# A change to a kernel

A Trainium2 kernel in raw Bass. Each change is traced through the code before it is run; then its result is given, and at the end why.

## The inputs

From the reference program:

~~~python
D_MODEL = 1024
BATCH = 1
SEQ = 1024
DEPTH = 1
DEC_BATCH = 8
DEC_SEQ = 4
PAST_LEN = 4096
PAGE_SIZE = 128
POOL_WINDOWS = (2, 4, 8, 16)
N_POOL_GROUPS = len(POOL_WINDOWS)
POOL_WIDTH = D_MODEL // 2
POOL_GROUP = POOL_WIDTH // N_POOL_GROUPS
POOL_HIST = max(POOL_WINDOWS) - 1
ATTN_GROUPS = ((128, 1), (512, 4), (2048, 16))
N_ATTN_GROUPS = len(ATTN_GROUPS)
HEAD_DIM = 64
HEADS_PER_GROUP = D_MODEL // 256
GROUP_WIDTH = HEADS_PER_GROUP * HEAD_DIM
ROPE_THETA = 10000.0
QB = 128
D_FF = 11 * D_MODEL // 4
CONV_W = 3
RMS_EPS = 1e-6
GATE_OFF = POOL_WIDTH + 3 * N_ATTN_GROUPS * GROUP_WIDTH
IN_WIDTH = GATE_OFF + 2 * D_MODEL
kernel_name = 'hybrid_pool_dilated_attn_convffn_step'
_drawn_inputs = setup_inputs
def setup_inputs(seed: int = 0) -> dict:
    key = jax.random.key(seed)
    ks = iter(jax.random.split(key, 32))
    def nrm(shape, scale):
        return scale * jax.random.normal(next(ks), shape, jnp.float32)
    wb = [min(w, PAST_LEN) for w, _ in ATTN_GROUPS]
    kvs = (DEPTH, DEC_BATCH)
    hd = (HEADS_PER_GROUP, HEAD_DIM)
    return {
        'x_prompt': nrm((BATCH, SEQ, D_MODEL), 1.0),
        'x_sample': nrm((DEC_BATCH, DEC_SEQ, D_MODEL), 1.0),
        'state_pool': nrm((DEPTH, DEC_BATCH, POOL_HIST, POOL_WIDTH), 1.0),
        'cache_k_w128': nrm(kvs + (wb[0],) + hd, 1.0),
        'cache_v_w128': nrm(kvs + (wb[0],) + hd, 1.0),
        'cache_k_w512': nrm(kvs + (wb[1],) + hd, 1.0),
        'cache_v_w512': nrm(kvs + (wb[1],) + hd, 1.0),
        'cache_k_w2048': nrm(kvs + (wb[2],) + hd, 1.0),
        'cache_v_w2048': nrm(kvs + (wb[2],) + hd, 1.0),
        'state_ffn_conv': nrm((DEPTH, DEC_BATCH, CONV_W - 1, 2 * D_FF), 1.0),
        'norm_mix_pre': 1.0 + nrm((DEPTH, D_MODEL), 0.05),
        'norm_mix_post': 1.0 + nrm((DEPTH, D_MODEL), 0.05),
        'norm_ffn_pre': 1.0 + nrm((DEPTH, D_MODEL), 0.05),
        'norm_ffn_post': 1.0 + nrm((DEPTH, D_MODEL), 0.05),
        'w_in': nrm((DEPTH, D_MODEL, IN_WIDTH), D_MODEL ** -0.5),
        'b_gate': nrm((DEPTH, 2 * D_MODEL), 0.1),
        'pool_w': nrm((DEPTH, N_POOL_GROUPS, POOL_GROUP, POOL_GROUP), POOL_GROUP ** -0.5),
        'pool_scale': 1.0 + nrm((DEPTH, POOL_WIDTH), 0.1),
        'w_branch_pool': nrm((DEPTH, POOL_WIDTH, D_MODEL), POOL_WIDTH ** -0.5),
        'w_branch_attn': nrm((DEPTH, GROUP_WIDTH, D_MODEL), GROUP_WIDTH ** -0.5),
        'w_out': nrm((DEPTH, D_MODEL, D_MODEL), D_MODEL ** -0.5),
        'ffn_w_up': nrm((DEPTH, D_MODEL, 2 * D_FF), D_MODEL ** -0.5),
        'ffn_conv_w': nrm((DEPTH, CONV_W, 2 * D_FF), CONV_W ** -0.5),
        'ffn_conv_b': nrm((DEPTH, 2 * D_FF), 0.02),
        'ffn_w_down': nrm((DEPTH, D_FF, D_MODEL), D_FF ** -0.5),
    }
def setup_inputs(seed=0):
    import zlib
    import numpy as np
    out = dict(_drawn_inputs(seed))
    spreads = {}
    factors = {'ffn_conv_b': 3.542}
    for name, (base, spread) in spreads.items():
        noise = np.random.default_rng([zlib.crc32(name.encode()), seed]).standard_normal(out[name].shape)
        drawn = base * np.exp(spread * noise) if base else spread * noise
        out[name] = __import__('jax').numpy.asarray(drawn.astype(out[name].dtype))
    for name, factor in factors.items():
        out[name] = (out[name] * factor).astype(out[name].dtype)
    return out
~~~

## The kernel

This version passes the check below. Parts that the changes do not touch are left out, as marked.

~~~python
from contextlib import ExitStack
import numpy as np
import concourse.bass as bass
from concourse import mybir
F32 = mybir.dt.float32
F32R = mybir.dt.float32r
ALU = mybir.AluOpType
ACT = mybir.ActivationFunctionType
AX_X = mybir.AxisListType.X
P = 128
D = 1024
KC = D // P
TP = 1024
NB, NT = 8, 4
TS = NB * NT
T = TP + TS
PAST = 4096
NH, DH = 4, 64
GW = NH * DH
WINDOWS = ((128, 1), (512, 4), (2048, 16))
NG = len(WINDOWS)
QKV = 3 * GW
POOLS = (2, 4, 8, 16)
PW = 512
HIST = 15
GATE = PW + NG * QKV
F = 2816
FC = F // P
SCALE = DH ** -0.5
EPS = 1e-6
NTILE = 9
LAST = T - P
OWN = P - TS
# ... lines 34 to 40 stand in the diff
NPAR_A, NPAR_B = 20 + 4 * FC, 4 * FC
NU = 8
STRIDE = (1, 4, 8)
def first_token(g, u):
    return (u * P, TP // 2 * (u % 2) + u // 2, u)[g]
def has_prev(g, u):
    return (u > 0, u % 2 == 1, False)[g]
def constants():
    inv = (np.float32(10000.0) ** (-np.arange(0, DH, 2, dtype=np.float32) / np.float32(DH))).astype(np.float32)
    pos = np.concatenate([np.arange(TP), np.tile(PAST + np.arange(NT), NB)]).astype(np.float32)
    ang = (pos[:, None] * inv[None, :]).astype(np.float32)
    cos, sin = np.cos(ang).astype(np.float32), np.sin(ang).astype(np.float32)
    both = np.concatenate([cos, -sin, sin], axis=1)
    rows = np.stack([first_token(g, u) + STRIDE[g] * np.arange(P) for g in range(NG) for u in range(NU)]
                    + [np.tile(np.arange(TP, T), P // TS)])
    rope = np.ascontiguousarray(both[rows].transpose(1, 0, 2))
    q, k = np.arange(P)[:, None], np.arange(P)[None, :]
    mask = np.zeros((P, 3, P), np.float32)
    mask[:, 0] = np.where(k >= q, 0, MASKED)
    mask[:, 1] = np.where(k <= q, 0, MASKED)
    mask[:, 2] = np.where((k <= q) & (k % 2 == q % 2), 0, MASKED)
    t = (np.arange(P) // NH % NT)[:, None]
    smask = np.zeros((P, P + NT), np.float32)
    smask[:, :P] = np.where(k >= t, 0, MASKED)
    smask[:, P:] = np.where(np.arange(NT)[None, :] <= t, 0, MASKED)
    cnt = np.ones((P, 4, 16), np.float32)
    for g, w in enumerate(POOLS):
        cnt[:, g] = w / np.minimum(np.arange(16) + 1, w)
    return {"c_ident": np.eye(P, dtype=np.float32), "c_rope": rope, "c_mask": mask, "c_smask": smask, "c_count": cnt}
def build(nc, io):
    ctx = ExitStack()
    with ctx:
# ... lines 73 to 95 left out
        pss = sb("pss", [P, 2, NTILE])
        prms = sb("prms", [P, 2, NTILE])
        prstd = sb("prstd", [P, 2, NTILE])
        PNAT = sb.end()
# ... lines 100 to 109 left out
        TW = sb.end()
# ... lines 111 to 150 left out
        Z = sb.end()
        merged = sb("merged", [P, KC, T])
# ... lines 153 to 220 left out
        wo_stage += [at(o)(f"wo_stage{4 + i}", [P, D]) for i, o in enumerate((BA_STAGE, BA_STAGE + 4 * D, TW, TW + 4 * D))]
        sb = at(HT)
        wo_hi = sb("wo_hi", [P, KC, D], F32R)
        wo_lo = sb("wo_lo", [P, KC, D], F32R)
        assert sb.end() <= V
        mg_hi = [at(TW + 4 * KC * P * (4 + s))(f"mg_hi{s}", [P, KC, P], F32R) for s in range(2)]
        mg_first = at(TW + 4 * KC * P * 2)("mg_first", [P, KC, P], F32R)
        mg_lo = at(Z)("mg_lo", [P, KC, T], F32R)
        row = at(PNAT)("row", [P, D])
# ... lines 230 to 289 left out
        PS = ctx.enter_context(nc.psum_tensor("PS", [P, 8, 512], F32))
# ... lines 291 to 314 left out
        def tokens(x, g, u, k):
            t0, step = first_token(g, u), STRIDE[g]
            if step == 1:
                return x[:, k, t0:t0 + P]
            return x[:, k, t0:t0 + step * (P - 1) + 1:step]
# ... lines 320 to 352 left out
        ht_turned = [sem(f"ht_turned{n}") for n in range(2)]
# ... lines 354 to 429 left out
        o_mm = sem("o_mm")
        o_ss = sem("o_ss")
        o_rms = sem("o_rms")
        o_step = sem("o_step")
# ... lines 434 to 460 left out
        HALF_TILES = [i for i, n in enumerate(ORDER) if n * P + P > HALF]
        t_sums, TS0 = a_pT_hi, 2 * NU
# ... lines 463 to 470 left out
        def _(sp):
            def load_x(i):
                n = ORDER[i]
# ... lines 474 to 641 left out
            for i, n in enumerate(ORDER):
                t0, rows = tile_of(n)
                sp.wait_ge(o_x2, i + 1 + 2)
                sp.dma_start(x2s[t0:t0 + rows, :], xb[i % 4][0:rows, :]).then_inc(x2_out, 16)
# ... lines 646 to 653 left out
            with sp.Fori(0, NB) as b:
                for a, name in ((0, "k"), (1, "v")):
                    load_up(b * 2 + (a + 1))
                    load_history(b * 2 + (a + 1))
                    for g, (w, _) in enumerate(WINDOWS):
# ... lines 659 to 715 left out
        def _(pool):
# ... lines 717 to 774 left out
            for g, (w, _) in enumerate(WINDOWS):
# ... lines 776 to 782 left out
            pool.wait_ge(s_oT, 2)
            pool.dma_start(ats, oacc[:, :]).then_inc(ats_out, 16)
            def sums(f):
                x11, x12, x21, x22 = (tw_stage[a][:, h * HK:(h + 1) * HK, :] for a in range(2) for h in range(2))
                pool.wait_ge(w_lo, f * 7 + (U0 - 1))
                pool.wait_ge(wq_in[1][0], f * 16 + (WQ0[1] + 16))
                pool.wait_ge(wq_in[1][1], f * 16 + (WQ0[1] + 16))
                pool.tensor_tensor(ws_sum[0][:, :, :], x21, x22, ALU.add).then_inc(w_sum, 1)
                pool.wait_ge(wq_in[0][0], f * 16 + (WQ0[0] + 16))
                pool.wait_ge(w_sum, f * 4 + (U0 + 1))
                pool.tensor_tensor(ws_sum[1][:, :, :], ws_sum[0][:, :, :], x11, ALU.subtract).then_inc(w_sum, 1)
                pool.tensor_tensor(ws_sum[2][:, :, :], x11, x21, ALU.subtract).then_inc(w_sum, 1)
                pool.wait_ge(w_lo, f * 7 + U0)
                pool.wait_ge(wq_in[0][1], f * 16 + (WQ0[0] + 16))
                pool.wait_ge(w_sum, f * 4 + (U0 + 2))
                pool.tensor_tensor(ws_sum[3][:, :, :], x12, ws_sum[1][:, :, :], ALU.subtract).then_inc(w_sum, 1)
            def second_half(i):
                n = ORDER[i]
                a, b = max(n * P - HALF, 0), n * P + tile_of(n)[1] - HALF
                pool.wait_ge(t_step, U0 + 2 * HALF_TILES.index(i) + 2)
                pool.tensor_tensor(t_sum[3][:, :, a:b], t_sum[2][:, :, a:b], h1[:, 0:HK, a:b], ALU.subtract)
                pool.tensor_tensor(t_sum[4][:, :, a:b], h1[:, HK:KC, a:b], t_sum[2][:, :, a:b], ALU.subtract).then_inc(t_sums, 1)
            def low_t(count, n, b):
                pool.wait_ge(t_hi_done, U0 + count)
                pool.tensor_tensor(t_lo[n][:, :, b * BH:(b + 1) * BH], t_sum[n][:, :, b * BH:(b + 1) * BH],
                                   t_hi[n][:, :, b * BH:(b + 1) * BH].bitcast(F32), ALU.subtract).then_inc(t_sums, 1)
            for i in HALF_TILES[:3]:
                second_half(i)
            pool.wait_ge(x2_out, 16 * 7 + U0)
            pool.wait_ge(hn_ready[1], 7)
            sums(0)
            pool.wait_ge(o_mm, 9 + 2)
            pool.memset(chist[:, :, :], 0.0).then_inc(pool_set, 1)
            low_t(1, 2, 0)
            second_half(HALF_TILES[3])
            second_half(HALF_TILES[4])
            low_t(3, 4, 0)
            low_t(7, 4, 1)
            cp = io["conv_p"][0, 0].rearrange("i (a f p) -> i f a p", a=2, p=P)
            cs = io["conv_s"][0].rearrange("b i (a f p) -> (b i) f a p", a=2, p=P)
            def store(i, x, more=True):
                f = i * 2 + x
                pool.wait_ge(act_ready, f + 1)
                pool.dma_start(acts[bass.ds(f * P, P), :], cact[x][:, :]).then_inc(act_out[x], 16)
                if more:
                    sums(f + 2)
                pool.wait_ge(cnat_done, f + 1)
                pool.dma_start(cp[:, bass.ds(f, 1)].rearrange("r o a p -> r (o a) p"), cnat[0:2, :, :]).then_inc(cnat_out, 16)
                pool.dma_start(cs[:, bass.ds(f, 1)].rearrange("r o a p -> r (o a) p"), cnat[2:2 + 2 * NB, :, :])\
                    .then_inc(cnat_out, 16)
            sums(1)
            with pool.Fori(0, FC // 2 - 1) as i:
                for x in range(2):
                    store(i, x)
            for x in range(2):
                store(FC // 2 - 1, x, False)
        @block.tensor
        def _(pe):
            def credit(s, n):
                pe.nop().then_inc(s, n)
            for s in ht_turned:
                credit(s, 2)
            credit(s_pv, 3)
            credit(o_mm, 2)
            def turn_tile(u, tiles, n, s, bank):
# ... lines 848 to 852 left out
                last.then_inc(ht_turned[u], 1)
            def sample_rows(bank, w_hi, w_lo, width, k):
                passes = (((2 * TS, smp[k // HK][:, k % HK, :], w_hi), (TS, smp[k // HK][:, k % HK, 0:TS], w_lo)))
                for i, (rows, x, w) in enumerate(passes if k < KC - 1 else passes[::-1]):
                    last = pe.matmul(PS[0:rows, bank, 0:width], x, w[:, k, :], start=(k == 0 and i == 0), stop=(k == KC - 1 and i == 1))
                return last
            def v_slot(g, n):
# ... lines 860 to 866 left out
                for k in range(KC):
# ... lines 868 to 872 left out
                    for i, (x, w) in enumerate(((hT_hi, wv_hi), (hT_hi, wv_lo), (hT_lo, wv_hi))):
# ... lines 874 to 876 left out
            def qk_slot(g, j):
# ... lines 878 to 884 left out
                for k in range(KC):
# ... lines 886 to 889 left out
                    for i, (x, w) in enumerate(((hT_hi, wqk_hi), (hT_hi, wqk_lo), (hT_lo, wqk_hi))):
# ... lines 891 to 972 left out
            def channels(pair, s, kc, x_hi, x_lo, free, copied, between=None, first=None):
# ... lines 974 to 976 left out
                for k in range(kc):
                    if between and k in between:
                        between[k]()
                    for j, (w, x) in enumerate(((tw_hi, x_hi), (tw_hi, x_lo), (tw_lo, x_hi))):
# ... lines 981 to 984 left out
            def map_pooled(m):
# ... lines 986 to 991 left out
                for j, (w, x) in enumerate(((pw_hi, zp_hi), (pw_hi, zp_lo), (pw_lo, zp_hi))):
# ... lines 993 to 1065 left out
            def branch(j, bank):
# ... lines 1067 to 1070 left out
                elif j < KC - 1:
                    pe.wait_ge(ba_used, j)
                else:
                    pe.wait_ge(sga_done, KC)
                for k in range(2):
                    for n, (w, x) in enumerate(((ba_hi, attnT_hi), (ba_hi, attnT_lo), (ba_lo, attnT_hi))):
                        for b in range(NBLK):
                            last = pe.matmul(PS[:, bank + b, 0:BW], w[:, k, j * P:(j + 1) * P], x[:, k, b * BW:(b + 1) * BW],
                                             start=(k == 0 and n == 0), stop=(k == 1 and n == 2))
                last.then_inc(ba_done, 1)
            pe.wait_ge(merge_done, KC + 1)
            pe.wait_ge(p_nat, 1)
            channels(PAIR_GA, 0, KC, hT_hi, hT_lo, sig_done, KC + 1,
                     {1: turn_heads, 3: lambda: turn_attn(0), 6: lambda: turn_attn(1)})
            channels(PAIR_GA, 1, KC, hT_hi, hT_lo, merge_done, KC + 1,
                     {1: lambda: turn_attn(2), 4: lambda: turn_attn(3), 7: turn_sample})
            branch(0, 0)
            for j in range(2, KC):
                channels(PAIR_GA + j // 2, j % 2, KC, hT_hi, hT_lo, sga_done, j, first=3)
                branch(j - 1, 0)
            branch(KC - 1, 3)
            def out_tile(i):
                t0, rows = tile_of(ORDER[i])
# ... lines 1094 to 1099 stand in the diff
                        pe.wait_ge(mg_done, 1 if k < KC - 2 else 2)
                    if i == 0 and k == 0:
                        pe.wait_ge(ba_used, KC - 1)
                    hi, lo = (mg_hi[i % 2] if i else mg_first)[:, k, 0:rows], mg_lo[:, k, t0:t0 + rows]
                    for j, (x, w) in enumerate(((hi, wo_hi), (hi, wo_lo), (lo, wo_hi))):
                        for b in range(2):
                            last = pe.matmul(PS[0:rows, 2 * (i % 2) + b, :], x, w[:, k, b * 512:(b + 1) * 512],
                                             start=(k == 0 and j == 0), stop=(k == KC - 1 and j == 2))
                last.then_inc(o_mm, 1)
            def turn_out(i):
                rows, bank = tile_of(ORDER[i])[1], 6 if i == 8 else 4 + 2 * (i % 2)
                pe.wait_ge(hn_ready[1], i + 1)
                pe.wait_ge(ht_done[1], i + 2 if i == 8 else i + 1)
                for c in range(KC):
                    last = pe.transpose(PS[:, bank + c // 4, (c % 4) * P:(c % 4) * P + rows],
                                        row[0:rows, c * P:(c + 1) * P], ident[0:rows, 0:rows])
                last.then_inc(ht_turned[1], 1)
            for i in range(NTILE):
                out_tile(i)
                if i:
                    turn_out(i - 1)
            def turn_tails(f):
                pe.wait_ge(ctail_done, f * 2 + 2)
                pe.wait_ge(cnat_done, f)
                for a in range(2):
                    last = pe.transpose(PS[0:2 + 2 * NB, 7, a * P:(a + 1) * P], ctail[a][:, :], ident[:, :])
                last.then_inc(ctail_t, 1)
            def turn_history(f):
                pe.wait_ge(chist_in, f * 16 + 16)
                pe.wait_ge(cedge, f)
                for a in range(2):
                    last = pe.transpose(PS[:, 6, a * P:(a + 1) * P], chist[:, a, :], ident[:, :])
                last.then_inc(chist_t, 1)
            def product(n, q, slot, bank, blocks=(0, 1)):
                hi, lo = RIGHT[n]
                pe.wait_ge(w_lo, q + (U0 + 1))
                for k in range(HK):
                    for j, (w, x) in enumerate(((wr_hi, hi), (wr_hi, lo), (wr_lo, hi))):
                        for b in blocks:
                            last = pe.matmul(PS[:, bank + b, 0:BH], w[slot][:, k, :], x[:, k, b * BH:(b + 1) * BH],
                                             start=(k == 0 and j == 0), stop=(k == HK - 1 and j == 2))
                return last
            def up(f, r, first=False):
                q, slot = f * 7, [(7 * r + i) % 4 for i in range(7)]
                if not first:
# ... lines 1145 to 1151 stand in the diff
                if first:
                    turn_out(8)
                    pe.wait_ge(t_sums, TS0 + 4)
                    product(6, q + 2, slot[2], 4, (0,))
                    pe.wait_ge(u_out, U0 + 1)
                    pe.wait_ge(t_lo_done, U0 + 1)
                    product(7, q + 3, slot[3], 2, (0,))
                    pe.wait_ge(t_lo_done, U0 + 2)
                    product(6, q + 2, slot[2], 4, (1,)).then_inc(p_done, 1)
                    turn_history(f)
                    pe.wait_ge(t_lo_done, U0 + 3)
                    product(7, q + 3, slot[3], 2, (1,)).then_inc(p_done, 1)
                    pe.wait_ge(t_sums, TS0 + 8)
                else:
                    product(6, q + 2, slot[2], 4).then_inc(p_done, 1)
                    turn_history(f)
                    pe.wait_ge(u_out, f + (U0 + 1))
                    product(7, q + 3, slot[3], 2).then_inc(p_done, 1)
                pe.wait_ge(c_out, f * 7 + (U0 + 1))
                product(4, q + 4, slot[4], 0).then_inc(p_done, 1)
                if first:
                    pe.wait_ge(t_lo_done, U0 + 5)
                else:
                    turn_tails(f - 1)
                pe.wait_ge(c_out, f * 7 + (U0 + 2))
                product(5, q + 5, slot[5], 4).then_inc(p_done, 1)
                pe.wait_ge(c_out, f * 7 + (U0 + 4))
                product(3, q + 6, slot[6], 0).then_inc(p_done, 1)
            pe.wait_ge(ht_done[1], 7 + 2)
# ... lines 1181 to 1186 left out
            for G in range(3):
                tiles = [(3 * G + x, (3 * G + x) % 4, x * P) for x in range(3)]
                def part(f, n, pair, t0):
                    slot, rows = (G * FC + f) % NWD, tile_of(n)[1]
                    if n == 8:
                        passes = ((2 * TS, wd_hi), (TS, wd_lo))
                        for j, (both, w) in enumerate(passes if f < FC - 1 else passes[::-1]):
                            for b in range(2):
                                mm = pe.matmul(PS[0:both, 2 * pair + b, :], as_hi[slot][:, t0:t0 + both], w[slot][:, b * 512:(b + 1) * 512],
                                               start=(f == 0 and j == 0), stop=(f == FC - 1 and j == 1))
                        return mm
                    for j, (x, w) in enumerate(((as_hi, wd_hi), (as_hi, wd_lo), (as_lo, wd_hi))):
                        for b in range(2):
                            mm = pe.matmul(PS[0:rows, 2 * pair + b, :], x[slot][:, t0:t0 + rows], w[slot][:, b * 512:(b + 1) * 512],
                                           start=(f == 0 and j == 0), stop=(f == FC - 1 and j == 2))
                    return mm
                for f in range(FC - LATE):
                    pe.wait_ge(wd_lo_done, G * FC + f + 1)
                    for n, pair, t0 in [tiles[1], tiles[2], tiles[0]] if G == 0 else tiles:
# ... lines 1206 to 1211 left out
                        mm = part(f, n, pair, t0)
# ... lines 1213 to 1216 left out
                for x, (n, pair, t0) in enumerate(late):
                    for f in range(FC - LATE, FC):
                        pe.wait_ge(wd_lo_done, G * FC + f + 1)
                        mm = part(f, n, pair, t0)
# ... lines 1221 to 1225 left out
        def _(act):
# ... lines 1227 to 1230 left out
            def split_turned(u, n):
                t0, c0 = (TP, OWN) if n == 8 else (n * P, 0)
                bank = 2 + 2 * u + 2 * (n % 2)
                act.wait_ge(ht_turned[u], n + 1 + 2)
                act.activation(hT_hi[:, :, t0:t0 + P - c0],
# ... lines 1236 to 1245 left out
            def square(n):
                act.wait_ge(xr_in[n % 4], 16 * (n // 4 + 1 + (n == 8)))
                act.wait_ge(ss_done, n + 1)
                act.activation(junk[:, :], xr[n % 4][:, :], ACT.Square, accum_out=ss[:, 0, n:n + 1]).then_inc(ss_done, 1)
# ... lines 1250 to 1269 left out
            def exps(g, u):
# ... lines 1271 to 1273 left out
                for h in range(NH):
                    last = act.activation(Pm[:, h, lo:2 * P], Pm[:, h, lo:2 * P], ACT.Exp,
                                          bias=negm[:, h:h + 1], scale=SCALE,
                                          accum_out=ost[n % 4][:, GW + NH + h:GW + NH + h + 1])
# ... lines 1278 to 1368 left out
            act.activation(P_[:, :], S_[:, :], ACT.Exp, bias=snm[:, 0:1], scale=SCALE, accum_out=sden[:, 0:1]).then_inc(s_exp, 1)
# ... lines 1370 to 1404 left out
            def split_wo(k):
# ... lines 1406 to 1409 left out
                act.activation(wo_hi[:, k, :], wo_stage[k][:, :], ACT.Copy).then_inc(wo_hi_done, 1)
# ... lines 1411 to 1419 left out
            act.activation(ba_hi[:, :, :], ba_stage[:, :, :], ACT.Copy).then_inc(ba_split, 1)
            attn_turned(3)
            act.wait_ge(c_turned, 4 + 1)
            act.activation(attnT_hi[:, :, TP:T], PS[:, 7, 0:2 * TS].rearrange("p (c t) -> p c t", c=2), ACT.Copy).then_inc(c_hi, 1)
            for j in range(1, KC):
                gate_attn(j)
                if j < KC - 2:
                    split_tw(PAIR_GA + j // 2 + 1, j % 2, KC)
                if j == KC - 2:
                    act.wait_ge(tp_done[0], PAIR_UP)
                    act.wait_ge(sum_done, KC - 2)
                    act.activation(mg_first[:, 0:KC - 2, :], merged[:, 0:KC - 2, 0:P], ACT.Copy).then_inc(mg_hi_done, 1)
            for k in range(KC):
                split_wo(k)
            def split_merged(i):
                t0, rows = tile_of(ORDER[i])
                act.wait_ge(o_mm, i + 1)
                act.activation(mg_hi[i % 2][:, :, 0:rows], merged[:, :, t0:t0 + rows], ACT.Copy).then_inc(mg_hi_done, 1)
            def post_norm(i):
                n = ORDER[i]
                rows = tile_of(n)[1]
                act.wait_ge(o_mm, i + 1 + 2)
                if i == 0:
# ... lines 1443 to 1450 stand in the diff
            def pre_norm(i):
                n = ORDER[i]
                rows = tile_of(n)[1]
                act.wait_ge(o_x2, i + 1 + 2)
                act.activation(row[0:rows, :], xb[i % 4][0:rows, :], ACT.Square, accum_out=ss[0:rows, 1, n:n + 1]).then_inc(ss_done, 1)
                act.wait_ge(ss_done, i + 1 + 10)
                act.activation(rms[0:rows, 1, n:n + 1], ss[0:rows, 1, n:n + 1], ACT.Sqrt, bias=eps[0:rows, 0:1],
                               scale=1.0 / D).then_inc(rms_done[1], 1)
            def out_turned(i):
                t0, rows = tile_of(ORDER[i])
                bank = 6 if i == 8 else 4 + 2 * (i % 2)
                front = min(max(HALF - t0, 0), rows)
                act.wait_ge(ht_turned[1], i + 1 + 2)
                both = PS[:, bank:bank + 2, :].rearrange("p b (c t) -> p (b c) t", t=P)
                if front:
                    act.activation(h1[:, :, t0:t0 + front], both[:, :, 0:front], ACT.Copy)
                    act.activation(h2_hi[:, 0:HK, t0:t0 + front], both[:, 0:HK, 0:front], ACT.Copy)
                act.activation(h2_hi[:, HK:KC, t0:t0 + rows], both[:, HK:KC, 0:rows], ACT.Copy).then_inc(ht_hi[1], 1)
            def split_weights(q, slot, src):
                if not isinstance(q, int) or q >= 4:
                    act.wait_ge(p_done, q + (U0 - 3))
                act.activation(wr_hi[slot][:, :, :], src, ACT.Copy).then_inc(w_hi, 1)
            def quarter(f, r, a, h, place):
                act.wait_ge(wq_in[a][h], f * 16 + (WQ0[a] + 16))
                split_weights(f * 7 + place, (7 * r + place) % 4, tw_stage[a][:, h * HK:(h + 1) * HK, :])
            def summed(f, r, n, place):
                act.wait_ge(w_sum, f * 4 + (U0 + n))
                split_weights(f * 7 + place, (7 * r + place) % 4, ws_sum[n - 1][:, :, :])
            def split_t(n, b):
                act.activation(t_hi[n][:, :, b * BH:(b + 1) * BH], t_sum[n][:, :, b * BH:(b + 1) * BH], ACT.Copy).then_inc(t_hi_done, 1)
            act.wait_ge(sum_done, KC)
            act.activation(mg_first[:, KC - 2:KC, :], merged[:, KC - 2:KC, 0:P], ACT.Copy).then_inc(mg_hi_done, 1)
            split_merged(1)
            for i in range(NTILE):
                post_norm(i)
                if i + 2 < NTILE:
                    split_merged(i + 2)
                if i:
                    out_turned(i - 1)
                if i == 8:
                    act.wait_ge(o_mm, 9 + 2)
                    summed(0, 0, 2, 2)
                    act.wait_ge(ht_done[1], 6 + 2)
                    act.wait_ge(t_sums, TS0 + 3)
                    split_t(2, 0)
                pre_norm(i)
                if i == 7:
                    quarter(0, 0, 0, 0, 0)
                    quarter(0, 0, 0, 1, 1)
            split_t(3, 0)
            summed(0, 0, 3, 3)
            act.wait_ge(p_done, U0 + 1)
            act.activation(p1[:, :, :], PS[:, 2:4, 0:BH], ACT.Copy).then_inc(u_out, 1)
            out_turned(8)
            split_t(4, 0)
            split_t(1, 0)
            act.wait_ge(ht_done[1], 9 + 2)
            split_t(2, 1)
            act.wait_ge(t_sums, TS0 + 6)
            for n in (3, 4, 1):
                split_t(n, 1)
            def split_down(q):
                slot = q % NWD
                wide = min(3 * P, T - 3 * P * DOWN[q][0])
                act.wait_ge(wd_in[slot], 32 * (q // NWD + 1))
                if q >= NWD:
                    act.wait_ge(wd_used, q - NWD + 1)
                act.activation(wd_hi[slot][:, :], wd_stage[slot][:, :], ACT.Copy)
                act.activation(as_hi[slot][:, 0:wide], as_stage[slot][:, 0:wide], ACT.Copy).then_inc(wd_hi_done, 1)
            def conv_start(f, a):
# ... lines 1521 to 1578 left out
            for G in range(3):
                for q in range(max(G * FC + 2, 4), min((G + 1) * FC + 2, len(DOWN))):
                    split_down(q)
                for x in range(3):
# ... lines 1583 to 1594 left out
                    act.activation(fjunk[0:rows, :], src, ACT.Square, accum_out=pss[0:rows, 1, n:n + 1]).then_inc(o_ss, 1)
                    act.wait_ge(o_ss, 9 + i + 1)
                    act.activation(prms[0:rows, 1, n:n + 1], pss[0:rows, 1, n:n + 1], ACT.Sqrt, bias=eps[0:rows, 0:1],
                                   scale=1.0 / D).then_inc(o_rms, 1)
        @block.vector
        def _(dve):
# ... lines 1601 to 1613 left out
            def scale(u, n, tiles, gain):
                dve.wait_ge(ht_turned[u], n + 1)
                dve.scalar_tensor_tensor(tiles[n % 2][:, :], xr[n % 4][:, :] if u == 0 else xnat[:, n, :], rstd[:, u, n:n + 1], gain[:, :],
                                         ALU.mult, ALU.mult).then_inc(hn_ready[u], 1)
            def low(u, n):
                t0, c0 = (TP, OWN) if n == 8 else (n * P, 0)
                dve.wait_ge(ht_hi[u], n + 3 if n == 8 else n + 1)
                bank = 2 + 2 * u + 2 * (n % 2)
                last = dve.tensor_tensor(hT_lo[:, :, t0:t0 + P - c0],
                                  PS[:, bank:bank + 2, :].rearrange("p b (c t) -> p (b c) t", t=P)[:, :, c0:P],
                                  hT_hi[:, :, t0:t0 + P - c0].bitcast(F32), ALU.subtract)
# ... lines 1625 to 1637 left out
            def rotate(g, j):
                slot, bank, row = g * NTILE + j, (j + 1) % 2, g * NU + j - 1 if j else NG * NU
# ... lines 1640 to 1651 left out
                dve.tensor_tensor(t1.rearrange("p (h c) -> p h c", c=32), z.rearrange("p (h c) -> p h c", c=32),
                                  rope[0:rows, row:row + 1, 0:32].to_broadcast([rows, 16, 32]), ALU.mult).then_inc(rope_part, 1)
                halves = z.rearrange("p (h a c) -> p h a c", a=2, c=32)
                rot = t2.rearrange("p (h a c) -> p h a c", a=2, c=32)
                for a in range(2):
                    dve.tensor_tensor(rot[:, :, a, :], halves[:, :, 1 - a, :],
                                      rope[0:rows, row:row + 1, 32 + 32 * a:64 + 32 * a].to_broadcast([rows, 8, 32]),
# ... lines 1659 to 1661 left out
                if j:
                    dve.tensor_tensor(zr[j % 3][:, :], t1, t2, ALU.add).then_inc(rope_done, 1)
                    return
                dve.tensor_tensor(zr[0][0:rows, :], t1, t2, ALU.add).then_inc(rope_part, 1)
# ... lines 1666 to 1668 left out
                dve.tensor_tensor(zr[0][0:TS, :], zr[0][0:TS, :], rt1[0:TS, :], ALU.add).then_inc(rope_done, 1)
            def sample_values(g):
# ... lines 1671 to 1674 left out
                dve.tensor_tensor(vsm[0:TS, :], PS[0:TS, NU % 2, 0:GW], vsm[0:TS, :], ALU.add).then_inc(s_step, 1)
            def maxima(g, u):
# ... lines 1677 to 1683 left out
                add = mask[:, 2 * P:3 * P] if g == 2 else mask[:, lo:2 * P]
                for h in range(NH):
                    c, hh = divmod(h, 2)
                    last = dve.tensor_tensor_reduce(Pm[:, h, lo:2 * P], PS[:, 3 + hh, 2 * c * P + lo:2 * (c + 1) * P], add,
                                                    1.0, -3.0e38, ALU.add, ALU.max, ost[n % 4][:, GW + h:GW + h + 1])
# ... lines 1689 to 1703 left out
            def sample_scores(g, b):
                n = g * NB + b
                dve.wait_ge(s_prod, n + 1)
                dve.tensor_reduce(sct[:, g, b * (NT * NH):(b + 1) * (NT * NH)],
                                  qb[n % 2][:, :, :].rearrange("p t (h d) -> p (t h) d", d=DH), AX_X, ALU.add)\
# ... lines 1709 to 1723 left out
            low(0, 0)
# ... lines 1725 to 1727 left out
            low(0, 1)
            for n in range(NTILE):
                if n + 3 < NTILE:
                    norm(n + 3)
                if n + 2 < NTILE:
                    low(0, n + 2)
# ... lines 1734 to 1736 left out
            dve.wait_ge(ht_turned[0], 9 + 2)
# ... lines 1738 to 1771 left out
            def pool_tile(m):
# ... lines 1773 to 1775 left out
                while w < POOLS[m]:
                    dst = bufs[0]
                    step(dve.tensor_tensor(dst[:, 2 * w - 1:EW], src[:, 2 * w - 1:EW], src[:, w - 1:EW - w], ALU.add))
# ... lines 1779 to 1804 left out
            sstep(dve.tensor_reduce(S_[:, NG * P:NK], sq[:, :, :], AX_X, ALU.add))
            sstep(dve.tensor_tensor(S_[:, NG * P:NG * P + NT], S_[:, NG * P:NG * P + NT], smask[:, P:P + NT], ALU.add))
            dve.wait_ge(s_turned, 1)
            sstep(dve.tensor_tensor(S_[:, 0:P], PS[:, 7, 0:P], smask[:, 0:P], ALU.add))
# ... lines 1809 to 1814 left out
            for n in range(1, NT + 2):
                v = snew[:, n, 1, :] if n < NT else srow[:, n - NT + 1, 2, :]
                sstep(dve.scalar_tensor_tensor(oacc[:, :], v, P_[:, NG * P + n:NG * P + n + 1], oacc[:, :], ALU.mult, ALU.add))
# ... lines 1818 to 1823 left out
            def gated(j, last):
# ... lines 1825 to 1829 left out
                dve.tensor_tensor(merged[:, bass.ds(j, 1), :].rearrange("p a (b t) -> p (a b) t", b=NBLK), PS[:, 3:6, 0:BW],
                                  sg[:, :].rearrange("p (b t) -> p b t", b=NBLK), ALU.mult).then_inc(merge_done, 1)
            NSTEP = 10
            def combine(n):
# ... lines 1834 to 1846 left out
                step(dve.tensor_tensor(ctot[:, :], cwt[:, 0, :], cwt[:, 1, :], ALU.add))
                step(dve.tensor_tensor(ctot[:, :], ctot[:, :], cwt[:, 2, :], ALU.add))
# ... lines 1849 to 1855 left out
                step(dve.tensor_tensor(cnum[:, 0, :], cnum[:, 0, :], cnum[:, 1, :], ALU.add))
                step(dve.tensor_tensor(cnum[:, 0, :], cnum[:, 0, :], cnum[:, 2, :], ALU.add))
# ... lines 1858 to 1868 left out
            sstep(dve.tensor_tensor(oT[:, :], PS[0:DH, 6, P:2 * P], oT[:, :], ALU.add))
            dve.tensor_tensor(oT[:, :], PS[0:DH, 6, 2 * P:3 * P], oT[:, :], ALU.add).then_inc(s_oT, 1)
# ... lines 1871 to 1875 left out
            def gated_attn(j):
# ... lines 1877 to 1882 left out
                dve.tensor_tensor(merged[:, j, :], merged[:, j, :], g[:, :], ALU.add).then_inc(sum_done, 1)
            def low_wo(k):
                dve.wait_ge(wo_hi_done, k + 1)
                dve.tensor_tensor(wo_lo[:, k, :], wo_stage[k][:, :], wo_hi[:, k, :].bitcast(F32), ALU.subtract)\
                   .then_inc(wo_lo_done, 1)
            dve.wait_ge(s_turned, 3)
            sstep(dve.tensor_tensor(oacc[:, :], PS[:, 6, NG * P:NG * P + DH], oacc[:, :], ALU.add))
# ... lines 1890 to 1899 left out
                              attnT_hi[:, :, TP:T].bitcast(F32), ALU.subtract).then_inc(c_lo, 1)
            for j in range(1, KC - 2):
                if j > 1:
                    gated_attn(j - 2)
                low_tw(PAIR_GA + j // 2 + 1, j % 2, KC)
            gated_attn(KC - 4)
            gated_attn(KC - 3)
            def low_first(lo, hi, part):
                dve.wait_ge(mg_hi_done, part)
                dve.tensor_tensor(mg_lo[:, lo:hi, 0:P], merged[:, lo:hi, 0:P], mg_first[:, lo:hi, :].bitcast(F32),
                                  ALU.subtract).then_inc(mg_done, 1)
            low_first(0, KC - 2, 1)
            low_wo(0)
            low_wo(1)
            gated_attn(KC - 2)
            low_wo(2)
            low_wo(3)
            low_wo(4)
            gated_attn(KC - 1)
            low_wo(5)
            low_first(KC - 2, KC, 2)
            low_wo(6)
            low_wo(7)
# ... lines 1923 to 1939 stand in the diff
                n = ORDER[i]
                rows = tile_of(n)[1]
                dve.wait_ge(rms_done[1], i + 1)
                dve.reciprocal(rstd[0:rows, 1, n:n + 1], rms[0:rows, 1, n:n + 1]).then_inc(rstd_done[1], 1)
                dve.wait_ge(rstd_done[1], i + 1)
                dve.scalar_tensor_tensor(row[0:rows, :], xb[i % 4][0:rows, :], rstd[0:rows, 1, n:n + 1], gb2[0:rows, :],
                                         ALU.mult, ALU.mult).then_inc(hn_ready[1], 1)
            steps = [0]
            def out_turned(i):
                t0, rows = tile_of(ORDER[i])
                bank = 6 if i == 8 else 4 + 2 * (i % 2)
                front = min(max(HALF - t0, 0), rows)
                dve.wait_ge(ht_hi[1], i + 1)
                both = PS[:, bank:bank + 2, :].rearrange("p b (c t) -> p (b c) t", t=P)
                y12, y22 = both[:, 0:HK, front:rows], both[:, HK:KC, front:rows]
                a, b = t0 + front - HALF, t0 + rows - HALF
                if front == rows:
                    dve.tensor_tensor(h2_lo[:, :, t0:t0 + rows], both[:, :, 0:rows], h2_hi[:, :, t0:t0 + rows].bitcast(F32),
                                      ALU.subtract).then_inc(ht_done[1], 1)
                    return
                dve.tensor_tensor(t_sum[1][:, :, a:b], y12, h1[:, 0:HK, a:b], ALU.subtract).then_inc(t_step, 1)
                dve.tensor_tensor(h2_lo[:, HK:KC, t0:t0 + rows], both[:, HK:KC, 0:rows], h2_hi[:, HK:KC, t0:t0 + rows].bitcast(F32), ALU.subtract)
                if front:
                    dve.tensor_tensor(h2_lo[:, 0:HK, t0:t0 + front], both[:, 0:HK, 0:front], h2_hi[:, 0:HK, t0:t0 + front].bitcast(F32),
                                      ALU.subtract)
                dve.wait_ge(t_step, steps[0] + U0 + 1)
                dve.tensor_tensor(t_sum[2][:, :, a:b], y22, t_sum[1][:, :, a:b], ALU.subtract).then_inc(t_step, 1)
                dve.wait_ge(t_step, steps[0] + U0 + 2)
                dve.nop().then_inc(ht_done[1], 1)
                steps[0] += 2
            def low_weights(q, slot, src):
                dve.wait_ge(w_hi, q + (U0 + 1))
                dve.tensor_tensor(wr_lo[slot][:, :, :], src, wr_hi[slot][:, :, :].bitcast(F32), ALU.subtract).then_inc(w_lo, 1)
            def quarter(f, r, a, h, place):
                low_weights(f * 7 + place, (7 * r + place) % 4, tw_stage[a][:, h * HK:(h + 1) * HK, :])
            def summed(f, r, n, place):
                low_weights(f * 7 + place, (7 * r + place) % 4, ws_sum[n - 1][:, :, :])
            def low_t(count, n, b):
                dve.wait_ge(t_hi_done, U0 + count)
                dve.tensor_tensor(t_lo[n][:, :, b * BH:(b + 1) * BH], t_sum[n][:, :, b * BH:(b + 1) * BH],
                                  t_hi[n][:, :, b * BH:(b + 1) * BH].bitcast(F32), ALU.subtract).then_inc(t_lo_done, 1)
# ... lines 1981 to 1986 stand in the diff
                if i == 8:
                    out_turned(7)
                renorm(i)
                if 0 < i < 8:
                    out_turned(i - 1)
                if i == 7:
                    quarter(0, 0, 0, 0, 0)
                    quarter(0, 0, 0, 1, 1)
            summed(0, 0, 2, 2)
            low_t(2, 3, 0)
            summed(0, 0, 3, 3)
            out_turned(8)
            dve.wait_ge(t_sums, TS0 + 6)
            low_t(5, 2, 1)
            low_t(6, 3, 1)
            low_t(4, 1, 0)
            low_t(8, 1, 1)
            dve.wait_ge(pool_set, 2)
            for a in range(2):
                dve.memset(cext[a][:, 0:2], 0.0)
            def samples(x, width):
                return x.rearrange("p (b t) -> p b t", t=width)
            def low_down(q):
# ... lines 2010 to 2021 left out
            def c11(f):
                dve.wait_ge(p_done, f * 7 + (U0 + 2))
                dve.wait_ge(u_out, f + (U0 + 1))
                dve.tensor_tensor(cext[0][:, 2:2 + HALF].rearrange("p (b t) -> p b t", b=2), PS[:, 0:2, 0:BH], p1[:, :, :],
                                  ALU.add).then_inc(c_out, 1)
            def with_p6(f):
                dve.wait_ge(p_done, f * 7 + (U0 + 3))
                dve.tensor_tensor(u2[:, :, :], PS[:, 4:6, 0:BH], p1[:, :, :], ALU.add).then_inc(c_out, 1)
            def with_p7(f):
                dve.wait_ge(p_done, f * 7 + (U0 + 4))
                dve.wait_ge(c_out, f * 7 + (U0 + 2))
                dve.tensor_tensor(u3[:, :, :], PS[:, 2:4, 0:BH], u2[:, :, :], ALU.add).then_inc(c_out, 1)
            def c21(f):
                dve.wait_ge(p_done, f * 7 + (U0 + 5))
                dve.wait_ge(c_out, f * 7 + (U0 + 3))
                dve.tensor_tensor(cext[1][:, 2:2 + HALF].rearrange("p (b t) -> p b t", b=2), PS[:, 0:2, 0:BH], u3[:, :, :],
                                  ALU.add).then_inc(c_out, 1)
            def second_half(a, bank, u):
                dve.tensor_tensor(cext[a][:, 2 + HALF:2 + HALF + BH], PS[:, bank, 0:BH], u[:, 0, :], ALU.add)
                dve.tensor_tensor(cext[a][:, 2 + HALF + BH:2 + TP], PS[:, bank + 1, 0:BH - TS], u[:, 1, 0:BH - TS], ALU.add)
                return dve.tensor_tensor(samples(cext[a][:, 2 + TP:CW_], 6)[:, :, 2:6], samples(PS[:, bank + 1, BH - TS:BH], NT),
                                         samples(u[:, 1, BH - TS:BH], NT), ALU.add)
            def c22(f):
                dve.wait_ge(p_done, f * 7 + (U0 + 6))
                dve.tensor_tensor(u2[:, :, :], PS[:, 4:6, 0:BH], u2[:, :, :], ALU.add).then_inc(c_out, 1)
                dve.wait_ge(ctail_done, f * 2)
                second_half(1, 4, u3).then_inc(c_out, 1)
            def c12(f):
                dve.wait_ge(p_done, f * 7 + (U0 + 7))
                dve.wait_ge(c_out, f * 7 + (U0 + 5))
                second_half(0, 0, u2).then_inc(c_out, 1)
# ... lines 2053 to 2058 left out
            def near(f, a):
                dve.wait_ge(conv0[a], f + 1)
                dve.scalar_tensor_tensor(cacc[a][:, 2:CW_], cext[a][:, 1:CW_ - 1], taps[1][:, bass.ds(f + a * FC, 1)],
                                         cacc[a][:, 2:CW_], ALU.mult, ALU.add).then_inc(conv_step, 1)
            def far(f, a):
                dve.wait_ge(conv_step, f * 2 + (2 - a))
                dve.scalar_tensor_tensor(cacc[a][:, 2:CW_], cext[a][:, 0:CW_ - 2], taps[0][:, bass.ds(f + a * FC, 1)],
                                         cacc[a][:, 2:CW_], ALU.mult, ALU.add).then_inc(conv_done[a], 1)
# ... lines 2067 to 2123 left out
            for G in range(3):
                for q in range(max(G * FC + 2, 4), min((G + 1) * FC + 2, len(DOWN))):
                    low_down(q)
                for x in range(3):
# ... lines 2128 to 2132 left out
                    if n == 8:
# ... lines 2134 to 2136 left out
                        dve.tensor_tensor(fsum[:, :], src, fsum[:, :], ALU.add).then_inc(t_step, 1)
                        src = fsum[:, :]
                    dve.wait_ge(o_ss, 9 + i + 1)
# ... lines 2140 to 2148 left out
                    dve.scalar_tensor_tensor(ytmp[x][0:rows, :], ytmp[x][0:rows, :], prstd[0:rows, 1, n:n + 1], xnat[0:rows, n, :],
                                             ALU.mult, ALU.add).then_inc(y_ready, 1)
# ... lines 2151 to 2166 left out
~~~

## The check

Each version is built for the chip and then run in the instruction-level simulator with its race detector on. The run must end, and the outputs must be finite and agree with the reference within bounds. A version can fail by a data race, a semaphore race, a deadlock, NaN or inf, wrong values, a read of memory that it has not written, or a refusal by the build. The simulator fills memory that was never written with NaN and refuses most reads of bytes that still belong to an earlier tile.

## Change 1, to the kernel above

~~~diff
--- before.py
+++ after.py
@@ -34,7 +34,8 @@
 NBLK = 3
 BW = T // NBLK
 HALF, BH, HK = T // 2, T // 4, KC // 2
-ORDER = (0, 4, 1, 5, 2, 6, 3, 7, 8)
+ORDER = (0, 4, 1, 5, 2, 6, 3, 8, 7)
+SMALL = ORDER.index(8)
 U0 = NG * 8
 OW = GW + 2 * NH
 MASKED = -1.0e30
@@ -1094,6 +1095,15 @@
                 if i:
                     pe.wait_ge(mg_done, i + 2)
                 pe.wait_ge(o_x2, i + 1)
+                if i == SMALL:
+                    for k in range(KC):
+                        passes = ((2 * TS, wo_hi), (TS, wo_lo))
+                        for j, (both, w) in enumerate(passes if k < KC - 1 else passes[::-1]):
+                            for b in range(2):
+                                last = pe.matmul(PS[0:both, 2 * (i % 2) + b, :], mg_hi[i % 2][:, k, 0:both], w[:, k, b * 512:(b + 1) * 512],
+                                                 start=(k == 0 and j == 0), stop=(k == KC - 1 and j == 1))
+                    last.then_inc(o_mm, 1)
+                    return
                 for k in range(KC):
                     if i == 0:
                         pe.wait_ge(wo_lo_done, k + 1)
@@ -1145,7 +1155,7 @@
                     pe.wait_ge(c_out, f * 7 + (U0 - 4))
                 product(1, q, slot[0], 2).then_inc(p_done, 1)
                 if first:
-                    pe.wait_ge(o_step, 2 * NTILE)
+                    pe.wait_ge(o_step, 2 * NTILE + 2)
                 else:
                     pe.wait_ge(c_out, f * 7 + U0)
                 product(2, q + 1, slot[1], 0).then_inc(p_done, 1)
@@ -1443,8 +1453,11 @@
                     act.wait_ge(state_out, 16 * N_STATE)
                 else:
                     act.wait_ge(ht_turned[1], i + 2)
-                act.activation(row[0:rows, :], PS[0:rows, 2 * (i % 2):2 * (i % 2) + 2, :].rearrange("p b n -> p (b n)"), ACT.Square,
-                               accum_out=pss[0:rows, 0, n:n + 1]).then_inc(o_ss, 1)
+                psum, summed_ = PS[0:rows, 2 * (i % 2):2 * (i % 2) + 2, :].rearrange("p b n -> p (b n)"), row[0:rows, :]
+                if n == 8:
+                    act.wait_ge(o_step, 2 * i + 2)
+                    psum, summed_ = summed_, psum
+                act.activation(summed_, psum, ACT.Square, accum_out=pss[0:rows, 0, n:n + 1]).then_inc(o_ss, 1)
                 act.wait_ge(o_ss, i + 1)
                 act.activation(prms[0:rows, 0, n:n + 1], pss[0:rows, 0, n:n + 1], ACT.Sqrt, bias=eps[0:rows, 0:1],
                                scale=1.0 / D).then_inc(o_rms, 1)
@@ -1923,17 +1936,27 @@
             def low_merged(i):
                 t0, rows = tile_of(ORDER[i])
                 dve.wait_ge(mg_hi_done, i + 2)
-                dve.tensor_tensor(mg_lo[:, :, t0:t0 + rows], merged[:, :, t0:t0 + rows], mg_hi[i % 2][:, :, 0:rows].bitcast(F32),
+                low = mg_hi[i % 2][:, :, TS:2 * TS] if i == SMALL else mg_lo[:, :, t0:t0 + rows]
+                dve.tensor_tensor(low, merged[:, :, t0:t0 + rows], mg_hi[i % 2][:, :, 0:rows].bitcast(F32),
                                   ALU.subtract).then_inc(mg_done, 1)
+            def fold(i):
+                dve.wait_ge(o_mm, i + 1 + 2)
+                dve.wait_ge(ht_turned[1], i + 2)
+                flat = PS[0:2 * TS, 2 * (i % 2):2 * (i % 2) + 2, :].rearrange("p b n -> p (b n)")
+                dve.tensor_copy(row[0:TS, :], flat[TS:2 * TS, :]).then_inc(o_step, 1)
+                dve.wait_ge(o_step, 2 * i + 1)
+                dve.tensor_tensor(row[0:TS, :], flat[0:TS, :], row[0:TS, :], ALU.add).then_inc(o_step, 1)
             def residual(i):
                 n = ORDER[i]
                 rows = tile_of(n)[1]
                 dve.wait_ge(o_rms, i + 1)
                 dve.reciprocal(prstd[0:rows, 0, n:n + 1], prms[0:rows, 0, n:n + 1]).then_inc(o_step, 1)
-                dve.wait_ge(o_step, i * 2 + 1)
-                dve.scalar_tensor_tensor(row[0:rows, :], PS[0:rows, 2 * (i % 2):2 * (i % 2) + 2, :].rearrange("p b n -> p (b n)"),
+                steps_ = i * 2 + (2 if i >= SMALL else 0)
+                dve.wait_ge(o_step, steps_ + 1)
+                product = PS[0:rows, 2 * (i % 2):2 * (i % 2) + 2, :].rearrange("p b n -> p (b n)") if n < 8 else row[0:rows, :]
+                dve.scalar_tensor_tensor(row[0:rows, :], product,
                                          prstd[0:rows, 0, n:n + 1], gpost[0:rows, :], ALU.mult, ALU.mult).then_inc(o_step, 1)
-                dve.wait_ge(o_step, i * 2 + 2)
+                dve.wait_ge(o_step, steps_ + 2)
                 dve.wait_ge(x_in[i % 4], 16 * (i // 4 + 1))
                 dve.tensor_tensor(xb[i % 4][0:rows, :], xb[i % 4][0:rows, :], row[0:rows, :], ALU.add).then_inc(o_x2, 1)
             def renorm(i):
@@ -1981,6 +2004,8 @@
             low_merged(1)
             dve.wait_ge(gain_in, 48)
             for i in range(NTILE):
+                if i == SMALL:
+                    fold(i)
                 residual(i)
                 if i + 2 < NTILE:
                     low_merged(i + 2)
~~~

### Trace

1. Hunks in order.
 - `ORDER` swaps its last two entries, so position 7 is tile 8 (32 rows) and position 8 is tile 7 (128 rows); `SMALL` = 7.
 - PE `out_tile`: a branch for position 7, stacked stationary `mg_hi[1][:, k, 0:64]`, banks 2 and 3, `o_mm`.
 - PE `up`: the wait on `o_step` goes from 18 to 20.
 - ACT `post_norm`: for n == 8, a wait on `o_step`, source `row`, output PSUM.
 - DVE: `low_merged` writes `mg_hi[1][:, :, 32:64]` at position 7; new `fold`; `residual` has shifted counts and a `row` source for n == 8.
 - DVE loop: `fold(7)` before `residual(7)`.

2. Does the new order break position-keyed code? HALF = 528. Tiles with n*128+128 > 528 are 4, 5, 6, 8, 7 at positions 1, 3, 5, 7, 8, so `HALF_TILES` is [1, 3, 5, 7, 8] as before. Pool `second_half(7)` has n = 8: a = 496, b = 528. `second_half(8)` has n = 7: a = 368, b = 496. DVE `out_turned(7)` has t0 = 1024, front = 0 and the same a, b. Columns 0:264 of the sums need tiles 4, 5, 6, complete after position 5, so the early `split_t(2, 0)` behind `t_sums` TS0+3 is covered. The block 1 splits of sums 3, 4 and 1 wait for TS0+6, which includes both late tiles; that of sum 2 waits for `ht_done[1]` >= 11.

3. Banks of the transposes: position 7 gives 4+2 = 6 and position 8 gives 6, both keyed by i on all three engines. `turn_out(8)` waits for `ht_done[1]` >= 10; with the offset of 2 seen in the waits, positions 0..7 have been drained. The row count comes from `tile_of(ORDER[i])`, and 32-column transposes land at (c%4)*128, which `both[..., 0:rows]` reads.

4. Stacked operand. `split_merged(7)` waits for `o_mm` >= 8: credit 2 plus tiles 0..5, so tile 5, the last reader of `mg_hi[1]`, is done. It writes columns 0:32 and brings `mg_hi_done` to 9 (2 from `mg_first`, then one each for positions 1..7). `low_merged(7)` waits for 9, reads columns 0:32 and writes 32:64, disjoint. `mg_done` becomes 9, and PE waits for i+2 = 9. All 64 columns are written first, in an F32R tensor by ACT and DVE.

5. The products. k = 0: 64 rows with `wo_hi`, start set; then 32 rows with `wo_lo`. For k = 7 the order is reversed, ending with 64 rows and stop. As the Trainium skill's PSUM page says, a `first_mm` matmul clears the whole bank on the quadrants it writes; 64 rows cover quadrants 0 and 1, which both later widths use. Rows 0:32 hold hi·hi + hi·lo and rows 32:64 hold lo·hi; their sum equals the three products of the general branch. The width per bank is 512 columns. `wo_lo` is ready since position 0 waited for `wo_lo_done` up to 8.

6. Are banks 2 and 3 free? PE waits for `o_x2` >= 8, with the offset of 2 tiles 0..5, so `residual(5)` has read them, and ACT's read preceded that through `o_rms`.

7. `fold(7)`: waits for `o_mm` >= 10 (tiles 0..7) and `ht_turned[1]` >= 9 (credit 2, turns 0..6). `turn_out(6)` was the last reader of `row`; its input came from `renorm(6)`, itself after ACT's `pre_norm(6)` junk write. The copy takes PSUM partitions 32:64 to `row[0:32]`, whole fp32 elements starting on quadrant boundaries. Could the shift be illegal? An operand's partitions come from its own dim 0, and each operand carries its own start. The add has one PSUM input and one SBUF input, so the rule of one PSUM tensor input holds. The read-after-write on `row` is guarded by `o_step` >= 15.

8. `o_step` counts: `residual` 0..6 give 14; `fold` gives 15, 16. ACT waits for 2*7+2 = 16, after both fold instructions. `residual(7)`: `steps_` = 16, reciprocal makes 17, wait 17, product makes 18, wait 18. `residual(8)`: `steps_` = 18, waits 19 and 20. Position 6: `steps_` = 12, waits 13, 14, unaffected. The total is 20, what PE awaits before `product(2, ...)` overwrites banks 0 and 1. Every increment is from DVE, so no wait can be met by another engine's increment.

9. ACT swap: `psum, summed_ = summed_, psum` makes the source `row[0:32]` and the output PS rows 0:32 of banks 2 and 3. `activation(summed_, psum, ...)` therefore writes fp32 squares to PSUM, a 4-byte write, legal for ScalarE. Does this clobber a value still needed? Fold has finished reading at 16, and `residual(7)` reads `row`. Bank collision? DVE is idle on banks 2 and 3 until `o_rms` >= 8, and PE's tile 8 uses 0 and 1. `accum_out` sums the same 1024 squares.

10. PE's `product(1, ...)` goes into banks 2 and 3 right after the loop. It waits for `w_lo` >= U0+1, incremented by DVE `quarter(0, 0, 0, 0, 0)`, which waits for ACT's `w_hi`. ACT issues that after `post_norm(7)`, and DVE after `residual(7)`, where `o_rms` was awaited. The junk write is complete.

11. Circular wait at position 7? `fold` needs `turn_out(6)`, which needs `out_tile(7)`, `hn_ready[1]` >= 7 (from `renorm(6)`) and `ht_done[1]` >= 7 (`out_turned` 0..4). `out_tile(7)` needs `mg_done` 9, from DVE trip 5. ACT reaches `post_norm(7)` after `pre_norm(6)`, whose `o_x2` count is already there. Nothing depends on a later DVE step. At position 8, `out_tile(8)` needs `mg_done` 10 from DVE trip 6 and `o_x2` 9 from trip 6. No cycle.

12. Position 8 is now 128 rows: `xb[0]`, `row` and PS banks 0, 1 in full. `post_norm(8)` waits for `ht_turned[1]` >= 10, so `turn_out(7)` has read `row`. `mg_hi[0]` is used with 128 columns, `mg_lo` at 896:1024. ACT's next steps at i == 8 wait for `o_mm` >= 11, and Pool's `chist` memset does too. The body of `load_x`, the reload of `x2s` and the exact overlays are left out; the printed `n = ORDER[i]` and the store by `tile_of(n)` follow the order.

13. Weighing: no printed line yields a fault. The riskiest access is ACT's junk write to banks 2 and 3 and its read of `row`; `act.wait_ge(o_step, 2 * i + 2)` with count 16 closes it, and step 10 closes its far side. Residual doubt lies in the unprinted loads and overlays. The forecast is a pass.

Verdict before the run: it passes the check (chance of passing: 85 in 100).

### Result

The version passed the check. It also gave the right result on a Trainium2 chip.

## Why change 1 passed

A near version read memory that it had not written, or went out of bounds:

~~~text
RuntimeError: Attempt to read data for sbuf tensor h1_194 (id: 151) accessed memory that's potentially conflicting with
  - attnT_hi_171 (line 80, 
~~~

From that version to this one:

~~~diff
--- before.py
+++ after.py
@@ -35,5 +35,5 @@
 BW = T // NBLK
 HALF, BH, HK = T // 2, T // 4, KC // 2
-ORDER = (0, 4, 1, 8, 5, 2, 6, 3, 7)
+ORDER = (0, 4, 1, 5, 2, 6, 3, 8, 7)
 SMALL = ORDER.index(8)
 U0 = NG * 8
@@ -808,5 +808,5 @@
                 pool.tensor_tensor(t_lo[n][:, :, b * BH:(b + 1) * BH], t_sum[n][:, :, b * BH:(b + 1) * BH],
                                    t_hi[n][:, :, b * BH:(b + 1) * BH].bitcast(F32), ALU.subtract).then_inc(t_sums, 1)
-            for i in HALF_TILES[:4]:
+            for i in HALF_TILES[:3]:
                 second_half(i)
             pool.wait_ge(x2_out, 16 * 7 + U0)
@@ -816,4 +816,5 @@
             pool.memset(chist[:, :, :], 0.0).then_inc(pool_set, 1)
             low_t(1, 2, 0)
+            second_half(HALF_TILES[3])
             second_half(HALF_TILES[4])
             low_t(3, 4, 0)
@@ -1161,5 +1162,5 @@
                 if first:
                     turn_out(8)
-                    pe.wait_ge(t_sums, TS0 + 5)
+                    pe.wait_ge(t_sums, TS0 + 4)
                     product(6, q + 2, slot[2], 4, (0,))
                     pe.wait_ge(u_out, U0 + 1)
@@ -1504,5 +1505,5 @@
                     summed(0, 0, 2, 2)
                     act.wait_ge(ht_done[1], 6 + 2)
-                    act.wait_ge(t_sums, TS0 + 4)
+                    act.wait_ge(t_sums, TS0 + 3)
                     split_t(2, 0)
                 pre_norm(i)
~~~

The easiest break lies in where tile 8 stands in `ORDER`. For tile 8, t0 = 1024 and front = 0, so DVE `out_turned` and Pool `second_half` read `h1[:, 0:HK, a:b]` with a = 496, b = 528. ACT `out_turned` writes those columns: tile 3 gives 384:512, tile 4 gives 512:528 (front = 16). So tile 8 must follow tiles 3 and 4. `ORDER = (0, 4, 1, 5, 2, 6, 3, 8, 7)` puts 4, 3, 8 at positions 1, 6, 7, and `dve.wait_ge(ht_hi[1], i + 1)` covers the earlier ACT writes. Tile 7 reads 368:496, from tiles 2 and 3 at positions 4 and 6.

The near version's `ORDER = (0, 4, 1, 8, 5, 2, 6, 3, 7)` turns tile 8 at position 3 and tile 3 at position 7. Columns 496:512 of `h1` then had no write yet, and the bytes belonged to `attnT_hi`, as the message says. Likely the refused read is DVE's, since Pool's waits on `t_step` behind it. The counts `[:4]`, TS0+5 and TS0+4 there fit `HALF_TILES` = [1, 3, 4, 6, 8].

The rule, that tile 8 needs `h1` from tiles 3 and 4, comes from the code; the refusal comes from the message.

The trace in hindsight. The forecast was right. Steps 4 to 10 decide the stacked product, the fold, the `o_step` counts and the swapped ACT operands, and their numbers recount correctly. The gap is in step 2: it finds a = 496, b = 528 for tile 8 and checks that the sums are complete, but never asks which tiles write `h1` at those columns. Nor does step 13 name it as a risk. The run settles the doubt of steps 12 and 13 about loads and overlays in left-out lines for the simulator; the chip run gave the right result as well.

To carry over. When a tile order is permuted, list for each tile the columns of other tiles' results that it reads, here `h1[:, 0:HK, a:b]`, and check that their writers come earlier in the new order; matching counts do not show that.
